# A change to a kernel

A Trainium2 kernel in Tile for eight cores. Each change is traced through the code before it is run; then its result is given, and at the end why.

## The reference

~~~python
import jax, jax.numpy as jnp
from jax import lax
import numpy as np
D_MODEL = 1024
BATCH = 1
SEQ = 512
DEPTH = 2
N_META = 16
BLOCK_Q = 128
N_HEADS_SB = 8
N_HEADS_FOX = 8
HEAD_DIM = D_MODEL // (N_HEADS_SB + N_HEADS_FOX)
D_SB = N_HEADS_SB * HEAD_DIM
D_FOX = N_HEADS_FOX * HEAD_DIM
D_IN_ATTN = 3 * D_SB + 3 * D_FOX + N_HEADS_FOX
D_FF = 2816
POOL_WINDOWS = (2, 4, 8, 16)
N_POOL_GROUPS = len(POOL_WINDOWS)
POOL_GROUP = D_MODEL // N_POOL_GROUPS
RMS_EPS = 1e-6
N_EVEN = (DEPTH + 1) // 2
N_ODD = DEPTH // 2
kernel_name = "hybrid_stickbreak_fox_pool_macaron"
def rms_norm(x, g):
    xf = x.astype(jnp.float32)
    y = xf * lax.rsqrt(jnp.mean(xf * xf, axis=-1, keepdims=True) + RMS_EPS)
    return (y * g.astype(jnp.float32)).astype(x.dtype)
def swiglu(h, w_in, w_out):
    u = h @ w_in
    gate, up = u[..., :D_FF], u[..., D_FF:]
    return (jax.nn.silu(gate) * up) @ w_out
def attn_mixer(h, w_in, b_f, w_out):
    B, L, _ = h.shape
    proj = h @ w_in
    offs = np.cumsum([0, D_SB, D_SB, D_SB, D_FOX, D_FOX, D_FOX])
    def heads(i, n):
        t = proj[..., offs[i]:offs[i + 1]]
        return t.reshape(B, L, n, HEAD_DIM).transpose(0, 2, 1, 3)
    qa, ka, va = heads(0, N_HEADS_SB), heads(1, N_HEADS_SB), heads(2, N_HEADS_SB)
    qb, kb, vb = heads(3, N_HEADS_FOX), heads(4, N_HEADS_FOX), heads(5, N_HEADS_FOX)
    f_logit = proj[..., offs[6]:]
    log_f = jax.nn.log_sigmoid(f_logit.astype(jnp.float32) + b_f.astype(jnp.float32))
    c = jnp.cumsum(log_f, axis=1).transpose(0, 2, 1)
    scale = HEAD_DIM ** -0.5
    starts = [0] + list(range(N_META, L, BLOCK_Q))
    ends = starts[1:] + [L]
    out_sb, out_fox = [], []
    for q0, q1 in zip(starts, ends):
        tpos = jnp.arange(q0, q1)[:, None]
        spos = jnp.arange(q1)[None, :]
        strict = spos < tpos
        causal = spos <= tpos
        z = jnp.einsum('bhqd,bhkd->bhqk', qa[:, :, q0:q1], ka[:, :, :q1]).astype(jnp.float32) * scale
        log_not = jnp.where(strict, jax.nn.log_sigmoid(-z), 0.0)
        rest = lax.cumsum(log_not, axis=3, reverse=True) - log_not
        a_w = jnp.where(strict, jnp.exp(jax.nn.log_sigmoid(z) + rest), 0.0)
        out_sb.append(jnp.einsum('bhqk,bhkd->bhqd', a_w.astype(va.dtype), va[:, :, :q1]))
        s = jnp.einsum('bhqd,bhkd->bhqk', qb[:, :, q0:q1], kb[:, :, :q1]).astype(jnp.float32) * scale
        s = s + c[:, :, q0:q1, None] - c[:, :, None, :q1]
        p = jax.nn.softmax(jnp.where(causal, s, -jnp.inf), axis=-1)
        out_fox.append(jnp.einsum('bhqk,bhkd->bhqd', p.astype(vb.dtype), vb[:, :, :q1]))
    o_sb = jnp.concatenate(out_sb, axis=2).transpose(0, 2, 1, 3).reshape(B, L, D_SB)
    o_fox = jnp.concatenate(out_fox, axis=2).transpose(0, 2, 1, 3).reshape(B, L, D_FOX)
    return jnp.concatenate([o_sb, o_fox], axis=-1) @ w_out
def pool_mixer(h, w_pool, scale):
    B, L, _ = h.shape
    hf = h.astype(jnp.float32).reshape(B, L, N_POOL_GROUPS, POOL_GROUP)
    cs0 = jnp.concatenate([jnp.zeros((B, 1, N_POOL_GROUPS, POOL_GROUP), jnp.float32),
                           jnp.cumsum(hf, axis=1)], axis=1)
    t = jnp.arange(L)
    pooled = []
    for g, w in enumerate(POOL_WINDOWS):
        cg = cs0[:, :, g]
        upper = cg[:, 1:]
        lower = jnp.concatenate([jnp.zeros((B, w - 1, POOL_GROUP), jnp.float32),
                                 cg[:, :L - w + 1]], axis=1)
        cnt = jnp.minimum(t + 1, w).astype(jnp.float32)[None, :, None]
        pooled.append((upper - lower) / cnt - hf[:, :, g])
    p = jnp.stack(pooled, axis=2).astype(h.dtype)
    y = jnp.einsum('blgc,gcd->blgd', p, w_pool).reshape(B, L, D_MODEL)
    return y * scale
def setup_float32(seed: int = 0) -> dict:
    key = jax.random.key(0)
    ks = jax.random.split(key, 20)
    f32 = jnp.float32
    nrm = lambda k, shp, s: jax.random.normal(k, shp, f32) * s
    return {
        "x": nrm(ks[0], (BATCH, SEQ, D_MODEL), 1.0),
        "meta_tokens": nrm(ks[1], (N_META, D_MODEL), 1.0),
        "g_ffn1": 1.0 + nrm(ks[2], (DEPTH, D_MODEL), 0.02),
        "w_ffn1_in": nrm(ks[3], (DEPTH, D_MODEL, 2 * D_FF), D_MODEL ** -0.5),
        "w_ffn1_out": nrm(ks[4], (DEPTH, D_FF, D_MODEL), D_FF ** -0.5),
        "g_mix": 1.0 + nrm(ks[5], (DEPTH, D_MODEL), 0.02),
        "g_ffn2": 1.0 + nrm(ks[6], (DEPTH, D_MODEL), 0.02),
        "w_ffn2_in": nrm(ks[7], (DEPTH, D_MODEL, 2 * D_FF), D_MODEL ** -0.5),
        "w_ffn2_out": nrm(ks[8], (DEPTH, D_FF, D_MODEL), D_FF ** -0.5),
        "w_attn_in": nrm(ks[9], (N_EVEN, D_MODEL, D_IN_ATTN), D_MODEL ** -0.5),
        "b_forget": 2.0 + nrm(ks[10], (N_EVEN, N_HEADS_FOX), 0.1),
        "w_attn_out": nrm(ks[11], (N_EVEN, D_SB + D_FOX, D_MODEL), (D_SB + D_FOX) ** -0.5),
        "w_pool": nrm(ks[12], (N_ODD, N_POOL_GROUPS, POOL_GROUP, POOL_GROUP), POOL_GROUP ** -0.5),
        "pool_scale": 1.0 + nrm(ks[13], (N_ODD, D_MODEL), 0.02),
        "g_final": 1.0 + nrm(ks[14], (D_MODEL,), 0.02),
    }
def reference_float32(x, meta_tokens, g_ffn1, w_ffn1_in, w_ffn1_out, g_mix, g_ffn2,
              w_ffn2_in, w_ffn2_out, w_attn_in, b_forget, w_attn_out,
              w_pool, pool_scale, g_final):
    B = x.shape[0]
    meta = jnp.broadcast_to(meta_tokens[None].astype(x.dtype), (B, N_META, D_MODEL))
    h = jnp.concatenate([meta, x], axis=1)
    for layer in range(DEPTH):
        h = h + 0.5 * swiglu(rms_norm(h, g_ffn1[layer]), w_ffn1_in[layer], w_ffn1_out[layer])
        u = rms_norm(h, g_mix[layer])
        i = layer // 2
        if layer % 2 == 0:
            h = h + attn_mixer(u, w_attn_in[i], b_forget[i], w_attn_out[i])
        else:
            h = h + pool_mixer(u, w_pool[i], pool_scale[i])
        h = h + 0.5 * swiglu(rms_norm(h, g_ffn2[layer]), w_ffn2_in[layer], w_ffn2_out[layer])
    return rms_norm(h, g_final)[:, N_META:]
_drawn_inputs = setup_float32
def setup_float32(seed=0):
    import zlib
    import numpy as np
    out = dict(_drawn_inputs(seed))
    spreads = {}
    factors = {'g_ffn1': 4.646,
     'g_mix': 3.177,
     'g_ffn2': 5.957,
     'b_forget': 49.592,
     'pool_scale': 18.685,
     'g_final': 8.22}
    for name, (base, spread) in spreads.items():
        noise = np.random.default_rng([zlib.crc32(name.encode()), seed]).standard_normal(out[name].shape)
        drawn = base * np.exp(spread * noise) if base else spread * noise
        out[name] = __import__('jax').numpy.asarray(drawn.astype(out[name].dtype))
    for name, factor in factors.items():
        out[name] = (out[name] * factor).astype(out[name].dtype)
    return out
def setup_inputs():
    return {k: jnp.asarray(v).astype(jnp.bfloat16) for k, v in setup_float32(0).items()}
def reference(**inputs):
    out = reference_float32(**{k: v.astype(jnp.float32) for k, v in inputs.items()})
    return jax.tree.map(lambda v: v.astype(jnp.bfloat16), out)
~~~

## The kernel

This version passes the check below. Parts that the changes do not touch are left out, as marked.

~~~python
from concourse import mybir
import concourse.bass as bass
G8 = [list(range(8))]
ACT = mybir.ActivationFunctionType
ALU = mybir.AluOpType
AX = mybir.AxisListType
BF = mybir.dt.bfloat16
F32 = mybir.dt.float32
TH = 264
OWN = 33
HALO = 15
EXT = OWN + HALO
# ... lines 13 to 18 stand in the diff
        "w_ffn1_out": (None, c8, None),
        "w_ffn2_out": (None, c8, None),
    }
class K:
    def __init__(self, tc, ins, outs):
        self.tc, self.nc, self.ins, self.out = tc, tc.nc, ins, outs[0]
        self.alt = 0
    def pt(self, shape, dt, name, tag=None):
        if tag is None:
            return self.ph.tile(shape, dt, name=name)
        return self.ph.tile(shape, dt, name=name, tag=tag, bufs=2)
    def phase(self, name):
        return self.tc.tile_pool(name=name, bufs=1, reuse_waits="tile")
# ... lines 32 to 37 stand in the diff
        pool = self.psx if aux else self.psm
        return pool.tile([128, n], dt, name=name, tag="x" if aux else "m")
    def evac(self, out, in_, scale=None):
        nc = self.nc
        self.alt ^= 1
        if self.alt:
            if scale is None:
                nc.scalar.copy(out, in_)
            else:
                nc.scalar.activation(out, in_, ACT.Copy, scale=scale)
        else:
            if scale is None:
                nc.vector.tensor_copy(out, in_)
            else:
                nc.vector.tensor_scalar(out, in_, scale, None, ALU.mult)
    def consts(self):
        nc = self.nc
        self.ident = self.sb([128, 128], BF, "ident")
        self.identf = self.sb([128, 128], F32, "identf")
        self.ones = self.sb([128, 128], BF, "ones")
        self.onesf = self.sb([128, 128], F32, "onesf")
        self.mones = self.sb([128, 128], BF, "mones")
        self.mtri = self.sb([128, 128], BF, "mtri")
# ... lines 61 to 68 stand in the diff
        nc.vector.memset(zero[:], 0.0)
        nc.vector.memset(self.ones[:], 1.0)
        nc.vector.memset(self.mones[:], -1.0)
        def sel(out, in_, fill, mult, step, op, base=0):
            g.affine_select(out[:], in_[:], [[step, 128]], op, fill, base=base, channel_multiplier=mult)
        sel(self.ident, zero, 1.0, 1, -1, ALU.not_equal)
        sel(self.identf, zero, 1.0, 1, -1, ALU.not_equal)
        sel(self.mtri, self.mones, 0.0, 1, -1, ALU.is_ge)
        sel(self.trif, self.onesf, 0.0, -1, 1, ALU.is_ge)
        sel(self.nm_sb, zero, NEG, -1, 1, ALU.is_gt)
# ... lines 79 to 186 stand in the diff
        nc = self.nc
        n = min(128, FF - 128 * m)
        s = self.sb([128, TH], BF, f"s{key}{m}", tag="sil")
        if tanh:
            t = self.sb([128, TH], F32, f"t{key}{m}", tag="tnh")
            nc.scalar.activation(t[0:n], gp[0:n, 0:TH], ACT.Tanh, scale=0.5)
            nc.vector.scalar_tensor_tensor(s[0:n], t[0:n], 1.0, gp[0:n, 0:TH], ALU.add, ALU.mult)
# ... lines 194 to 266 stand in the diff
            (recv,) = cc.sems
# ... lines 268 to 302 stand in the diff
    def qkv(self, h, hn):
        nc, wa = self.nc, self.wa
        out = []
        for k in range(2):
            p = self.ps(f"qk{h}{k}")
            for c in range(8):
                nc.tensor.matmul(p[:, 0:TH], wa[:, c, 128 * k:128 * k + 128], hn[:, :, c, :], start=c == 0, stop=c == 7)
            t = self.pt([128, TH], BF, f"qkT{h}{k}")
            self.evac(t[:], p[:, 0:TH], 0.125 if k == 0 else None)
            out.append(t)
        hc = self.pt([128, 8, TH], BF, f"hc{h}")
        for lo, eng in ((0, nc.vector), (5, nc.gpsimd)):
            hi = 5 if lo == 0 else 8
            eng.tensor_copy(hc[:, lo:hi, :].rearrange("p c (r j) -> p c r j", j=OWN), hn[:, :, lo:hi, :].rearrange("p r c j -> p c r j"))
        v = self.pt([128, 3, 128], BF, f"v{h}")
        fl = self.pt([128, 3], F32, f"fl{h}")
        nc.vector.memset(fl[:], 0.0)
        for i, (a, b) in enumerate(CH):
# ... lines 321 to 357 left out
    def attn(self, hq, hn):
# ... lines 359 to 373 left out
        for hk, i, s0, n in chunks:
            p, t0, W = zmm("z", hk, i, s0, n, True)
            sp = self.pt([128, TH], BF, f"sp{hq}{hk}{i}")
# ... lines 377 to 413 left out
        def fox2(i):
            _, t0, n, mx, pr = fx[i]
# ... lines 416 to 452 left out
        o = self.ps(f"ofx{hq}", aux=True)
        ch = [(hk, i, (b - a) * OWN, a * OWN if hk == hq else 0) for hk in range(hq + 1) for i, (a, b) in enumerate(CH)]
        for x, (hk, i, n, t0) in enumerate(ch):
            nc.tensor.matmul(o[64:128, t0:TH], self.v[hk][0:n, i, 64:128], pT[0:n, 3 * hk + i, t0:TH], start=x == 0, stop=x == nch - 1, skip_group_check=True)
        nc.vector.tensor_copy(self.oT[hq][64:128], o[64:128, 0:TH])
    def o_exchange(self, h):
        nc = self.nc
        ob = self.sb([128, 8, OWN], BF, f"ob{h}")
        with self.tc.collective(replica_groups=G8, shared_outs=[ob[:]], sems=1) as cc:
            (recv,) = cc.sems
            inc = cc.remote_dma_broadcast_einops(ob[:], self.oT[h][:].rearrange("p (s j) -> p s j", j=OWN), remote_sem=recv, rearrange="R p S f -> S p R f")
            cc.wait_inc(recv, inc, acquire=[ob[:]])
        self.ob[h] = ob
    def oproj(self, h):
        nc = self.nc
        ob = self.ob[h]
        p = self.ps(f"op{h}")
        for f in range(8):
# ... lines 471 to 491 stand in the diff
            w = float(2 << g)
            for k in range(2):
                nc.vector.tensor_scalar(self.rc[0][:, 2 * g + k, :], t1[:], w, None, ALU.min)
            nc.vector.memset(self.rc[1][:, 2 * g:2 * g + 2, :], 1.0 / w)
# ... lines 496 to 526 stand in the diff
        s16 = self.pt([128, 2, EXT], F32, f"s16{h}", tag="s16")
        def add(o, i, sh):
            lo = 2 * sh - 1
            nc.vector.tensor_tensor(o[:, :, lo:EXT], i[:, :, lo:EXT], i[:, :, lo - sh:EXT - sh], ALU.add)
        add(s2, u[:], 1)
        add(s4, s2[:, 2:8], 2)
        add(s8, s4[:, 2:6], 4)
        add(s16, s8[:, 2:4], 8)
        pm = self.pt([128, 8, OWN], F32, f"pm{h}", tag="pm")
        for g, s in enumerate((s2, s4, s8, s16)):
            nc.vector.tensor_tensor(pm[:, 2 * g:2 * g + 2], s[:, 0:2, HALO:EXT], self.rc[h][:, 2 * g:2 * g + 2], ALU.mult)
        pb = self.pt([128, 8, OWN], BF, f"pb{h}", tag="pb")
        nc.vector.tensor_tensor(pb[:], pm[:], u[:, :, HALO:EXT], ALU.subtract)
        p = self.ps(f"py{h}")
        for c in range(8):
            g, mo = c // 2, c % 2
            for k in range(2):
                nc.tensor.matmul(p[:, OWN * c:OWN * c + OWN], self.wp[:, g, k, 128 * mo:128 * mo + 128], pb[:, 2 * g + k, :], start=k == 0, stop=k == 1)
# ... lines 545 to 554 stand in the diff
        ft = self.sb([OWN, 1024], BF, f"ft{h}")
        self.evac(ft[:], p[0:OWN, :])
        e = self.pt([OWN, 8, 1024], BF, f"fe{h}")
        with self.tc.collective(replica_groups=G8, shared_outs=[e[:]], sems=1) as cc:
            (recv,) = cc.sems
            inc = cc.remote_dma_broadcast_einops(e[:], ft[:], remote_sem=recv, repeat="R p f -> S p R f")
            cc.wait_inc(recv, inc, acquire=[e[:]])
        o = self.out[0]
        if h == 0:
            nc.sync.dma_start(out=o[0:17], in_=e[16:33, 0, :])
            nc.sync.dma_start(out=o[17:248].rearrange("(r j) d -> j r d", j=OWN), in_=e[:, 1:8, :])
# ... lines 566 to 588 stand in the diff
        hn = self.hn[h]
        return lambda c: hn[:, :, c, :]
    def run(self):
        nc, tc = self.nc, self.tc
        E = mybir.EngineType
# ... lines 594 to 677 stand in the diff
~~~

## The check

Each version is built for the chip and then run in the instruction-level simulator with its race detector on. The run must end, and the outputs must be finite and agree with the reference within bounds. A version can fail by a data race, a semaphore race, a deadlock, NaN or inf, wrong values, a read of memory that it has not written, or a refusal by the build. The simulator fills memory that was never written with NaN and refuses most reads of bytes that still belong to an earlier tile. Tile gives a tile its slot at its first write; tiles of one tag take their slots in the order in which the code first writes them, while other ready work may be reordered; a deadlock over slots is found when the kernel is built.

## Change 1, to the kernel above

~~~diff
--- before.py
+++ after.py
@@ -13,6 +13,8 @@
 FF = 352
 CH = [(0, 3), (3, 6), (6, 8)]
 NEG = -1.0e30
+EPS_HI = 134 / 2.0 ** 27
+EPS_LO = 1.0e-6 - EPS_HI
 def input_shard_spec():
     c8 = ("core_a", "core_b", "hbm")
     return {
@@ -32,6 +34,8 @@
     def sb(self, shape, dt, name, tag=None, bufs=None):
         if tag is None:
             return self.one.tile(shape, dt, name=name)
+        if shape[-1] in (EXT, 8 * HALO, TH + HALO):
+            return self.ph.tile(shape, dt, name=name, tag=tag, bufs=2)
         return self.rot.tile(shape, dt, name=name, tag=tag)
     def ps(self, name, dt=F32, aux=False):
         n = 512 if dt == F32 else 1024
@@ -61,8 +65,11 @@
         self.trif = self.sb([128, 128], F32, "trif")
         self.nm_sb = self.sb([128, 128], BF, "nm_sb")
         self.nm_fx = self.sb([128, 128], BF, "nm_fx")
-        self.mhalf = self.sb([128, EXT], F32, "mhalf")
-        nc.vector.memset(self.mhalf[:], -0.5)
+        self.oinv = self.sb([128, 128], BF, "oinv")
+        nc.vector.memset(self.oinv[:], 1.0 / 1024.0)
+        self.eps = self.sb([1, 2, EXT], BF, "eps")
+        nc.vector.memset(self.eps[:, 0, :], EPS_HI)
+        nc.vector.memset(self.eps[:, 1, :], EPS_LO)
         zero = self.sb([128, 128], F32, "zero")
         g = nc.gpsimd
         nc.vector.memset(self.onesf[:], 1.0)
@@ -79,108 +86,93 @@
         sel(self.nm_fx, zero, NEG, 1, -1, ALU.is_ge)
     def load_vectors(self):
         nc, ins = self.nc, self.ins
-        vt = self.sb([64, 128], BF, "vt")
-        vecs = [ins["g_ffn1"][0], ins["g_ffn1"][1], ins["g_mix"][0], ins["g_mix"][1],
-                ins["g_ffn2"][0], ins["g_ffn2"][1], ins["pool_scale"][0], ins["g_final"]]
-        names = ["f10", "f11", "m0", "m1", "f20", "f21", "ps", "fin"]
-        for i, v in enumerate(vecs):
-            eng = nc.gpsimd if i % 2 else nc.scalar
-            eng.dma_start(out=vt[8 * i:8 * i + 8, :], in_=v.rearrange("(c p) -> c p", p=128))
+        self.vt = vt = self.sb([64, 128], BF, "vt")
+        self.vnames = ["f10", "f11", "m0", "m1", "f20", "f21", "ps", "fin"]
+        for i, n in enumerate(("g_ffn1", "g_mix", "g_ffn2")):
+            nc.scalar.dma_start(out=vt[16 * i:16 * i + 16, :], in_=ins[n].rearrange("l (c p) -> (l c) p", p=128))
+        nc.scalar.dma_start(out=vt[48:56, :], in_=ins["pool_scale"][0].rearrange("(c p) -> c p", p=128))
+        nc.scalar.dma_start(out=vt[56:64, :], in_=ins["g_final"].rearrange("(c p) -> c p", p=128))
+    def vectors(self):
+        nc = self.nc
         pv = self.ps("pv", BF, aux=True)
-        nc.tensor.transpose(pv[:, 0:64], vt[:], self.ident[0:64, 0:64])
+        nc.tensor.transpose(pv[:, 0:64], self.vt[:], self.ident[0:64, 0:64])
         gv = self.sb([128, 64], F32, "gv")
         nc.vector.tensor_copy(gv[:], pv[:, 0:64])
-        self.g = {n: gv[:, 8 * i:8 * i + 8] for i, n in enumerate(names)}
-    def win_load(self, name, layer, tag, split=1):
-        nc = self.nc
-        w = self.wp2.tile([128, 8, 704], BF, name=tag, tag="wi")
-        src = self.ins[name][layer].rearrange("(c p) f -> p c f", p=128)
+        self.g = {n: gv[:, 8 * i:8 * i + 8] for i, n in enumerate(self.vnames)}
+    def win_load(self, name, layer, tag, split=8):
+        nc = self.nc
+        w = self.wp3.tile([128, 8, 704], BF, name=tag, tag="wi")
+        src = self.ins[name][layer].rearrange("(c p) (t f) -> p c t f", p=128, t=2)
         step = 8 // split
-        for s in range(split):
-            cs = slice(s * step, s * step + step)
-            nc.sync.dma_start(out=w[:, cs, 0:FF], in_=src[:, cs, bass.ds(self.pid * FF, FF)])
-            nc.sync.dma_start(out=w[:, cs, FF:704], in_=src[:, cs, bass.ds(self.pid * FF + 2816, FF)])
-        return w
+        out = []
+        def piece(c):
+            def go():
+                nc.sync.dma_start(out=w[:, c, :].rearrange("p (t f) -> p t f", t=2), in_=src[:, c, :, bass.ds(self.pid * FF, FF)])
+            return w[0:1, c, 0:1], go
+        return w, [piece(c) for c in range(8)]
     def wout_load(self, name, layer, tag):
         nc = self.nc
-        w = self.wp2.tile([128, 3, 1024], BF, name=tag, tag="wo")
+        w = self.wp3.tile([128, 3, 1024], BF, name=tag, tag="wo")
         src = self.ins[name][layer]
-        nc.sync.dma_start(out=w[:, 0:2, :], in_=src[0:256].rearrange("(c p) f -> p c f", p=128))
-        nc.sync.dma_start(out=w[0:96, 2, :], in_=src[256:352])
-        return w
+        def piece(m):
+            n = min(128, FF - 128 * m)
+            def go():
+                nc.sync.dma_start(out=w[0:n, m, :], in_=src[128 * m:128 * m + n])
+            return w[0:1, m, 0:1], go
+        return w, [piece(m) for m in range(3)]
+    def pump(self, n=1):
+        for _ in range(n):
+            if self.loads:
+                touch, go = self.loads.pop(0)
+                self.nc.vector.memset(touch, 0.0)
+                go()
     def start(self):
         nc, ins = self.nc, self.ins
         x, meta = ins["x"][0], ins["meta_tokens"]
-        self.xt = [self.pt([88, 1024], BF, f"xt{i}") for i in range(6)]
-        nc.sync.dma_start(out=self.xt[0][0:16, :], in_=meta[:, :])
-        nc.sync.dma_start(out=self.xt[0][16:88, :], in_=x[0:72])
-        for i in range(1, 3):
-            nc.sync.dma_start(out=self.xt[i][:], in_=x[88 * i - 16:88 * i + 72])
-    def start2(self):
-        nc, ins = self.nc, self.ins
-        x, meta = ins["x"][0], ins["meta_tokens"]
-        for i in range(3, 6):
-            nc.sync.dma_start(out=self.xt[i][:], in_=x[88 * i - 16:88 * i + 72])
-        hcat = self.dram.tile([TH, 1024], BF, name="hcat")
-        nc.gpsimd.dma_start(out=hcat[0:16], in_=meta[:, :])
-        nc.gpsimd.dma_start(out=hcat[16:TH], in_=x[0:248])
-        self.ow = [self.pt([OWN, 1024], BF, f"ow{h}") for h in range(2)]
-        nc.sync.dma_start(out=self.ow[1][:], in_=x[bass.ds(self.pid * OWN + 248, OWN)])
-        nc.sync.dma_start(out=self.ow[0][:], in_=hcat[bass.ds(self.pid * OWN, OWN)])
-    def first_norm(self, h):
-        nc = self.nc
-        hn = self.pt([128, 8, TH], BF, f"hn0_{h}")
-        xn = []
-        for i in range(3):
-            t = self.xt[3 * h + i]
-            junk = self.pt([88, 1024], BF, f"junk{i % 2}")
-            ss = self.pt([88, 1], F32, f"ss{h}{i}")
-            if i % 2 == 0:
-                nc.scalar.activation(junk[:], t[:], ACT.Square, accum_out=ss[:])
-            else:
-                nc.vector.scalar_tensor_tensor(junk[:], t[:], 1.0, t[:], ALU.mult, ALU.mult, accum_out=ss[:])
-            rs = self.pt([88, 1], F32, f"rs{h}{i}")
-            self.rstd_pow(rs[:], ss[:])
-            n = self.pt([88, 1024], BF, f"xn{h}{i}")
-            nc.vector.tensor_scalar(n[:], t[:], rs[:], None, ALU.mult)
-            xn.append(n)
-        self.hn0[h] = hn
+        self.own = [self.sb([49, 1024], BF, "ownA"), self.sb([OWN, 1024], BF, "ownB")]
+        e = self.own[0]
+        nc.scalar.dma_start(out=e[0:16], in_=meta[:, :])
+        nc.sync.dma_start(out=e[16:32], in_=x[bass.ds(((self.pid + 7) & 7) * OWN + 17, 16)])
+        nc.sync.dma_start(out=e[32:49], in_=x[bass.ds(self.pid * OWN, 17)])
+        nc.sync.dma_start(out=self.own[1][:], in_=x[bass.ds(self.pid * OWN + 248, OWN)])
+    def selector(self):
+        nc = self.nc
+        si = self.sb([49, OWN], mybir.dt.int32, "si")
+        nc.gpsimd.iota(si[:], [[-1, OWN]], base=0, channel_multiplier=1)
+        sf = self.sb([49, OWN], F32, "sf")
+        nc.vector.tensor_copy(sf[:], si[:])
+        pi = self.sb([128, 8], mybir.dt.int32, "pi")
+        nc.gpsimd.iota(pi[:], [[1, 8]], base=0, channel_multiplier=0)
+        pq = self.sb([128, 8], F32, "pq")
+        nc.vector.tensor_copy(pq[:], pi[:])
+        self.pf = self.sb([128, 1], F32, "pf")
+        nc.vector.tensor_copy(self.pf[:], pq[:, bass.ds(self.pidv, 1)])
+        off = self.sb([128, 1], F32, "off")
+        nc.vector.tensor_scalar(off[:], self.pf[:], 1.0, 16.0, ALU.min, ALU.mult)
+        self.sel = self.sb([49, OWN], BF, "sel")
+        nc.vector.tensor_scalar(self.sel[:], sf[:], off[0:49], None, ALU.is_equal)
+    def own_res(self, h):
+        nc = self.nc
+        r = self.sb([128, 8, EXT], F32, f"hres{h}")
+        p = self.ps(f"owp{h}", aux=True)
         for c in range(8):
-            p = self.ps(f"xtp{h}{c}", BF, aux=True)
-            for i in range(3):
-                nc.tensor.transpose(p[:, 88 * i:88 * i + 88], xn[i][:, 128 * c:128 * c + 128], self.ident[0:88, 0:88])
-            if c % 2:
-                nc.scalar.activation(hn[:, c, :], p[:, 0:TH], ACT.Copy, scale=self.g["f10"][:, c:c + 1])
-            else:
-                nc.vector.tensor_scalar(hn[:, c, :], p[:, 0:TH], self.g["f10"][:, c:c + 1], None, ALU.mult)
-    def own_res(self):
-        nc = self.nc
-        self.h = []
-        for h in range(2):
-            r = self.sb([128, 8, EXT], F32, f"hres{h}")
-            p = self.ps(f"owp{h}", BF, aux=True)
-            for c in range(8):
-                o = 34 * c
-                nc.tensor.transpose(p[:, o:o + OWN], self.ow[h][:, 128 * c:128 * c + 128], self.ident[0:OWN, 0:OWN])
-            nc.vector.tensor_copy(r[:, :, HALO:EXT], p[:, 0:272].rearrange("p (c j) -> p c j", j=34)[:, :, 0:OWN])
-            self.h.append(r)
-    def rstd_pow(self, out, in_):
-        nc = self.nc
-        nc.vector.tensor_scalar(out, in_, 1.0 / 1024.0, 1e-6, ALU.mult, ALU.add)
-        nc.gpsimd.tensor_tensor(out, out, self.mhalf[0:out.shape[0], 0:out.shape[1]], ALU.pow)
-    def rstd(self, key, n, in_):
+            s = self.sel[:] if h == 0 else self.ident[0:OWN, 0:OWN]
+            nc.tensor.matmul(p[:, OWN * c:OWN * c + OWN], self.own[h][:, 128 * c:128 * c + 128], s, start=True, stop=True)
+        nc.vector.tensor_copy(r[:, :, HALO:EXT], p[:, 0:TH].rearrange("p (c j) -> p c j", j=OWN))
+        self.h.append(r)
+    def warm(self, n):
+        p = self.ps("warm")
+        for _ in range(n):
+            self.nc.tensor.matmul(p[:, 0:512], self.ones[:], self.wz[:], start=True, stop=True)
+    def rstd(self, key, n, v):
         nc = self.nc
         I32 = mybir.dt.int32
-        v = self.sb([128, n], F32, f"rv{key}", tag=f"rv{n}")
-        i = self.sb([128, n], I32, f"ri{key}", tag=f"ri{n}")
         y = self.sb([128, n], F32, f"ry{key}", tag=f"ry{n}")
         t = self.sb([128, n], F32, f"rt{key}", tag=f"rt{n}")
-        nc.vector.tensor_scalar(v[:], in_, 1.0 / 1024.0, 1e-6, ALU.mult, ALU.add)
-        nc.vector.tensor_scalar(i[:], v[:].bitcast(I32), 1, None, ALU.logical_shift_right)
-        nc.vector.tensor_scalar(y[:].bitcast(I32), i[:], -1.0, float(0x5F3759DF), ALU.mult, ALU.add)
+        nc.vector.tensor_scalar(y[:].bitcast(I32), v.bitcast(I32), -0.5, float(0x5F3759DF), ALU.mult, ALU.add)
         for _ in range(2):
             nc.vector.scalar_tensor_tensor(t[:], y[:], -0.5, y[:], ALU.mult, ALU.mult)
-            nc.vector.tensor_tensor(t[:], t[:], v[:], ALU.mult)
+            nc.vector.tensor_tensor(t[:], t[:], v, ALU.mult)
             nc.vector.scalar_tensor_tensor(y[:], t[:], 1.5, y[:], ALU.add, ALU.mult)
         return y
     def glu(self, key, act, m, gp, up, tanh):
@@ -194,73 +186,79 @@
         else:
             nc.scalar.activation(s[0:n], gp[0:n, 0:TH], ACT.Silu)
         nc.vector.tensor_tensor(act[0:n, m, :], s[0:n], up[0:n, 0:TH], ALU.mult)
-    def ffn_first(self, key, hn, w, act):
-        nc = self.nc
-        ps = [(self.ps(f"g{key}{m}"), self.ps(f"u{key}{m}")) for m in range(3)]
-        for c in range(8):
-            for m in range(3):
-                n = min(128, FF - 128 * m)
-                for dst, off in zip(ps[m], (0, FF)):
+    def ffn(self, key, rhs, w, wo, ext=None, tanh=False):
+        nc = self.nc
+        lo = 0 if ext is None else HALO
+        act = self.sb([128, 3, TH + lo], BF, f"act{key}", tag=f"act{lo}")
+        if ext == 0:
+            nc.gpsimd.memset(act[:, :, 0:HALO], 0.0)
+        elif ext == 1:
+            nc.gpsimd.tensor_copy(act[0:96, :, 0:HALO], self.act0[0:96, :, TH:TH + HALO])
+            nc.gpsimd.tensor_copy(act[96:128, 0:2, 0:HALO], self.act0[96:128, 0:2, TH:TH + HALO])
+        self.act0 = act
+        for m in range(3):
+            n = min(128, FF - 128 * m)
+            gp, up = self.ps(f"g{key}{m}"), self.ps(f"u{key}{m}")
+            for dst, off in ((gp, 0), (up, FF)):
+                for c in range(8):
                     o = off + 128 * m
-                    nc.tensor.matmul(dst[0:n, 0:TH], w[:, c, o:o + n], hn[:, c, :], start=c == 0, stop=c == 7)
-        for m in range(3):
-            self.glu(key, act, m, ps[m][0], ps[m][1], False)
-    def ffn(self, key, rhs, w, wo, ext=None, tanh=False, first=None):
-        nc = self.nc
-        act = self.sb([128, 3, TH], BF, f"act{key}", tag="act")
-        if first is not None:
-            self.ffn_first(key, first, w, act)
+                    nc.tensor.matmul(dst[0:n, 0:TH], w[:, c, o:o + n], rhs(c), start=c == 0, stop=c == 7)
+                if off == 0:
+                    yield
+            self.glu(key, act[:, :, lo:TH + lo], m, gp, up, tanh)
             yield
-        else:
-            for m in range(3):
-                n = min(128, FF - 128 * m)
-                gp, up = self.ps(f"g{key}{m}"), self.ps(f"u{key}{m}")
-                for dst, off in ((gp, 0), (up, FF)):
-                    for c in range(8):
-                        o = off + 128 * m
-                        nc.tensor.matmul(dst[0:n, 0:TH], w[:, c, o:o + n], rhs(c), start=c == 0, stop=c == 7)
-                    if off == 0:
-                        yield
-                self.glu(key, act, m, gp, up, tanh)
-                yield
-        if ext is None:
-            P = self.sb([128, 8, 8, OWN], BF, f"P{key}", tag="P")
-            off = 0
-        else:
-            P = ext
-            off = HALO
-        self.P[key] = P
+        w_ = OWN + lo
+        self.P[key] = P = [self.sb([128, 8, 4, w_], BF, f"P{key}{k}", tag=f"P{k}{w_}") for k in range(2)]
         for f in range(8):
             op = self.ps(f"o{key}{f}")
             for m in range(3):
                 n = min(128, FF - 128 * m)
-                nc.tensor.matmul(op[:, 0:TH], wo[0:n, m, 128 * f:128 * f + 128], act[0:n, m, :], start=m == 0, stop=m == 2)
-            self.evac(P[:, :, f, off:off + OWN], op[:, 0:TH].rearrange("p (r j) -> p r j", j=OWN), 0.25 if tanh else 0.5)
+                nc.tensor.matmul(op[:, 0:TH + lo], wo[0:n, m, 128 * f:128 * f + 128], act[0:n, m, :], start=m == 0, stop=m == 2)
+            a = op[:, 0:TH + lo]
+            src = bass.AP(a.tensor, a.offset, [a.ap[0], [OWN, 8], [1, w_]])
+            self.evac(P[f // 4][:, :, f % 4, :], src, 0.25 if tanh else 0.5)
+            if f == 3:
+                self.Q[key] = [self.reduce(key + "0", P[0], w_)]
+            if f == 7:
+                self.Q[key].append(self.reduce(key + "1", P[1], w_))
             yield
     def reduce(self, key, P, n):
-        q = self.sb([128, 8 * n], BF, f"q{key}", tag=f"q{n}")
+        q = self.sb([128, 4 * n], BF, f"q{key}", tag=f"q{key[-1]}{n}")
         src = P[:].rearrange("p s c j -> p s (c j)")
         with self.tc.collective(replica_groups=G8, shared_outs=[q[:]], shared_ins=[P[:]], sems=1) as cc:
             (recv,) = cc.sems
             inc = cc.remote_dma_broadcast_einops(q[:], src, remote_sem=recv, reduce="R p S f -> S p f", op=ALU.add)
             cc.wait_inc(recv, inc, acquire=[q[:]], acquire_for_writing=[P[:]])
         return q[:].rearrange("p (c j) -> p c j", j=n)
-    def norm_rstd(self, key, h, lo):
+    def mean_start(self, key, n):
+        nc = self.nc
+        sp = self.ps(f"ssp{key}", aux=True)
+        for e in range(2):
+            nc.tensor.matmul(sp[:, 0:n], self.ones[0:1, :], self.eps[0:1, e, 0:n], start=e == 0, stop=False, skip_group_check=True)
+        return sp
+    def absorb(self, key, h, Q, g, lo):
         nc = self.nc
         n = EXT - lo
         sq = self.sb([128, 8, n], BF, f"sq{key}", tag=f"sq{n}")
-        nc.scalar.activation(sq[:], h[:, :, lo:EXT], ACT.Square)
-        sp = self.ps(f"ssp{key}", aux=True)
+        hg = self.sb([128, 8, n], F32, f"hg{key}", tag=f"hg{n}")
+        for k in range(2):
+            c = slice(4 * k, 4 * k + 4)
+            if Q is not None:
+                nc.vector.tensor_tensor(h[:, c, lo:EXT], h[:, c, lo:EXT], Q[k], ALU.add)
+            nc.scalar.activation(sq[:, c], h[:, c, lo:EXT], ACT.Square)
+        nc.vector.tensor_tensor(hg[:], h[:, :, lo:EXT], g.unsqueeze(2).to_broadcast([128, 8, n]), ALU.mult)
+        return sq, hg
+    def normed(self, key, sq, hg, out):
+        nc = self.nc
+        n = sq.shape[2]
+        sp = self.mean_start(key, n)
         for c in range(8):
-            nc.tensor.matmul(sp[:, 0:n], self.ones[:], sq[:, c, :], start=c == 0, stop=c == 7)
-        return self.rstd(key, n, sp[:, 0:n])
+            nc.tensor.matmul(sp[:, 0:n], self.oinv[:], sq[:, c, :], start=False, stop=c == 7, skip_group_check=True)
+        rs = self.rstd(key, n, sp[:, 0:n])
+        nc.vector.tensor_tensor(out, hg[:], rs[:].unsqueeze(1).to_broadcast([128, 8, n]), ALU.mult)
     def norm(self, key, h, g, lo, out):
-        nc = self.nc
-        n = EXT - lo
-        hg = self.sb([128, 8, n], F32, f"hg{key}", tag=f"hg{n}")
-        nc.vector.tensor_tensor(hg[:], h[:, :, lo:EXT], g.unsqueeze(2).to_broadcast([128, 8, n]), ALU.mult)
-        rs = self.norm_rstd(key, h, lo)
-        nc.vector.tensor_tensor(out, hg[:], rs[:].unsqueeze(1).to_broadcast([128, 8, n]), ALU.mult)
+        sq, hg = self.absorb(key, h, None, g, lo)
+        self.normed(key, sq, hg, out)
     def gather(self, key, mine, n, tag="hn"):
         e = self.sb([128, 8, n], BF, f"e{key}", tag=f"{tag}{n}")
         with self.tc.collective(replica_groups=G8, shared_outs=[e[:]], sems=1) as cc:
@@ -268,35 +266,49 @@
             inc = cc.remote_dma_broadcast_einops(e[:], mine, remote_sem=recv, repeat="R p f -> S p R f")
             cc.wait_inc(recv, inc, acquire=[e[:]])
         return e
-    def norm_gather(self, key, h, g, halo=False):
-        nc = self.nc
-        n = 8 * OWN + (8 * HALO if halo else 0)
-        mine = self.sb([128, n], BF, f"mine{key}", tag=f"mine{n}")
-        self.norm(key, h, g, HALO, mine[:, 0:8 * OWN].rearrange("p (c j) -> p c j", j=OWN))
+    def norm_gather(self, key, h, g, pre=None, halo=False):
+        nc = self.nc
+        n = 8 * OWN
+        sq, hg = pre or self.absorb(key, h, None, g, HALO)
+        mine = self.sb([128, n], BF, f"mine{key}", tag="mine")
+        self.normed(key, sq, hg, mine[:].rearrange("p (c j) -> p c j", j=OWN))
+        e = self.gather(key, mine[:], n)
         if halo:
-            nc.gpsimd.tensor_copy(mine[:, 8 * OWN:n].rearrange("p (c j) -> p c j", j=HALO), h[:, :, EXT - HALO:EXT])
-        e = self.gather(key, mine[:], n)
-        v = e[:, :, 0:8 * OWN].rearrange("p r (c j) -> p r c j", j=OWN)
-        return e, v
+            hm = self.sb([128, 8 * HALO], BF, f"hm{key}", tag="hm")
+            nc.vector.tensor_copy(hm[:].rearrange("p (c j) -> p c j", j=HALO), h[:, :, EXT - HALO:EXT])
+            self.es[key[-1]] = self.gather("h" + key, hm[:], 8 * HALO, tag="eh")
+        return e[:].rearrange("p r (c j) -> p r c j", j=OWN)
     def upd(self, h, q, lo):
         self.nc.vector.tensor_tensor(h[:, :, lo:EXT], h[:, :, lo:EXT], q, ALU.add)
     def attn_weights(self):
         nc = self.nc
         src = self.ins["w_attn_in"][0].rearrange("(c p) f -> p c f", p=128)
-        wa = self.sb([128, 8, 385], BF, "wa")
-        for k, b in enumerate((0, 1536, 512, 2048, 1024, 2560)):
-            nc.sync.dma_start(out=wa[:, :, 64 * k:64 * k + 64], in_=src[:, :, bass.ds(self.pid * 64 + b, 64)])
-        nc.sync.dma_start(out=wa[:, :, 384:385], in_=src[:, :, bass.ds(self.pid + 3072, 1)])
-        self.wa = wa
-        wo = self.sb([128, 8, 1024], BF, "wo")
+        self.wa = wa = self.sb([128, 8, 385], BF, "wa")
+        def piece(k, b, n, m):
+            def go():
+                nc.sync.dma_start(out=wa[:, :, k:k + n], in_=src[:, :, bass.ds(self.pid * m + b, n)])
+            return wa[0:1, 0, k:k + 1], go
+        out = [piece(64 * k, b, 64, 64) for k, b in enumerate((0, 1536, 512, 2048, 1024, 2560))]
+        out.append(piece(384, 3072, 1, 1))
+        return out
+    def attn_wo(self):
+        nc = self.nc
+        self.wo = wo = self.sb([128, 8, 1024], BF, "wo")
         so = self.ins["w_attn_out"][0]
-        nc.sync.dma_start(out=wo[0:64], in_=so[0:512].rearrange("(r p) f -> p r f", p=64))
-        nc.sync.dma_start(out=wo[64:128], in_=so[512:1024].rearrange("(r p) f -> p r f", p=64))
-        self.wo = wo
-        bfb = self.sb([128, 1], BF, "bfb")
-        nc.sync.dma_start(out=bfb[:], in_=self.ins["b_forget"][0:1, bass.ds(self.pid, 1)].to_broadcast([128, 1]))
+        def piece(k, r):
+            def go():
+                a = 512 * k + 64 * r
+                nc.sync.dma_start(out=wo[64 * k:64 * k + 64, r:r + 2], in_=so[a:a + 128].rearrange("(r p) f -> p r f", p=64))
+            return wo[64 * k:64 * k + 1, r, 0:1], go
+        return [piece(k, r) for k in range(2) for r in range(0, 8, 2)]
+    def attn_bias(self):
+        nc = self.nc
+        self.bfb = self.sb([128, 1], BF, "bfb")
+        nc.sync.dma_start(out=self.bfb[:], in_=self.ins["b_forget"][0:1, bass.ds(self.pid, 1)].to_broadcast([128, 1]))
+    def attn_setup(self):
+        nc = self.nc
         self.bf = self.sb([128, 1], F32, "bf")
-        nc.vector.tensor_copy(self.bf[:], bfb[:])
+        nc.vector.tensor_copy(self.bf[:], self.bfb[:])
         self.valid = self.sb([128, 3], F32, "valid")
         nc.vector.memset(self.valid[:], 1.0)
         nc.gpsimd.affine_select(self.valid[:, 2:3], self.valid[:, 2:3], [[0, 1]], ALU.is_gt, 0.0, base=66, channel_multiplier=-1)
@@ -471,21 +483,20 @@
             for r in range(8):
                 nc.tensor.matmul(p[:, OWN * f:OWN * f + OWN], self.wo[:, r, 128 * f:128 * f + 128], ob[:, r, :], start=r == 0, stop=r == 7)
         self.upd(self.h[h], p[:, 0:TH].rearrange("p (c j) -> p c j", j=OWN), HALO)
+    def pool_w(self):
+        nc = self.nc
+        self.wp = wp = self.sb([128, 4, 2, 256], BF, "wp")
+        def go():
+            nc.sync.dma_start(out=wp[:], in_=self.ins["w_pool"][0].rearrange("g (k p) d -> p g k d", p=128))
+        return [(wp[0:1, 0, 0, 0:1], go)]
     def pool_setup(self):
         nc = self.nc
-        wp = self.sb([128, 4, 2, 256], BF, "wp")
-        nc.sync.dma_start(out=wp[:], in_=self.ins["w_pool"][0].rearrange("g (k p) d -> p g k d", p=128))
-        self.wp = wp
         t1 = self.sb([128, OWN], F32, "t1")
         ti = self.sb([128, OWN], mybir.dt.int32, "ti")
         nc.gpsimd.iota(ti[:], [[1, OWN]], base=1, channel_multiplier=0)
         nc.vector.tensor_copy(t1[:], ti[:])
-        pf = self.sb([128, 1], F32, "pf")
-        pi = self.sb([128, 8], mybir.dt.int32, "pi")
-        nc.gpsimd.iota(pi[:], [[1, 8]], base=0, channel_multiplier=0)
-        pq = self.sb([128, 8], F32, "pq")
-        nc.vector.tensor_copy(pq[:], pi[:])
-        nc.vector.tensor_scalar(pf[:], pq[:, bass.ds(self.pidv, 1)], float(OWN), None, ALU.mult)
+        pf = self.sb([128, 1], F32, "pf33")
+        nc.vector.tensor_scalar(pf[:], self.pf[:], float(OWN), None, ALU.mult)
         nc.vector.tensor_scalar(t1[:], t1[:], pf[:], None, ALU.add)
         self.rc = [self.sb([128, 8, OWN], F32, f"rc{h}") for h in range(2)]
         for g in range(4):
@@ -496,31 +507,20 @@
         nc.vector.reciprocal(self.rc[0][:], self.rc[0][:])
     def pool_bufs(self):
         nc = self.nc
-        self.P2 = [self.pt([128, 8, 8, EXT], BF, f"P2_{h}") for h in range(2)]
         self.hz = self.pt([128, 2, 9, 8 * HALO], BF, "hz")
-        nc.vector.memset(self.P2[0][:, 0, :, 0:HALO], 0.0)
         nc.vector.memset(self.h[0][:, :, 0:HALO], 0.0)
+        nc.gpsimd.memset(self.hz[:, 0, 0, :], 0.0)
     def halo_res(self, h, e):
         nc = self.nc
-        n = 8 * OWN
         z = self.hz
-        if h == 0:
-            nc.gpsimd.memset(z[:, 0, 0, :], 0.0)
-        nc.gpsimd.tensor_copy(z[:, h, 1:9, :], e[:, :, n:n + 8 * HALO])
+        nc.gpsimd.tensor_copy(z[:, h, 1:9, :], e[:])
         if h == 0:
             nc.gpsimd.tensor_copy(z[:, 1, 0, :], z[:, 0, 8, :])
         nc.vector.tensor_copy(self.h[h][:, :, 0:HALO], z[:, h, bass.ds(self.pidv, 1), :].rearrange("p o (c j) -> p (o c) j", j=HALO))
-    def halo_part(self, h):
-        nc = self.nc
-        P = self.P2[h]
-        nc.gpsimd.tensor_copy(P[:, 1:8, 0:4, 0:HALO], P[:, 0:7, 0:4, OWN:EXT])
-        nc.vector.tensor_copy(P[:, 1:8, 4:8, 0:HALO], P[:, 0:7, 4:8, OWN:EXT])
-        if h == 0:
-            nc.gpsimd.tensor_copy(self.P2[1][:, 0, :, 0:HALO], P[:, 7, :, OWN:EXT])
-    def pool(self, h):
+    def pool(self, h, pre):
         nc = self.nc
         u = self.pt([128, 8, EXT], F32, f"u{h}", tag="u")
-        self.norm(f"pl{h}", self.h[h], self.g["m1"], 0, u[:])
+        self.normed(f"pl{h}", pre[0], pre[1], u[:])
         s2 = self.pt([128, 8, EXT], F32, f"s2{h}", tag="s2")
         s4 = self.pt([128, 6, EXT], F32, f"s4{h}", tag="s4")
         s8 = self.pt([128, 4, EXT], F32, f"s8{h}", tag="s8")
@@ -545,10 +545,10 @@
         y = self.pt([128, 8, OWN], F32, f"y{h}", tag="y")
         nc.vector.tensor_tensor(y[:], p[:, 0:TH].rearrange("p (c j) -> p c j", j=OWN), self.g["ps"].unsqueeze(2).to_broadcast([128, 8, OWN]), ALU.mult)
         self.upd(self.h[h], y[:], HALO)
-    def final(self, h):
+    def final(self, h, pre):
         nc = self.nc
         fo = self.sb([128, 8, OWN], BF, f"fo{h}")
-        self.norm(f"fin{h}", self.h[h], self.g["fin"], HALO, fo[:])
+        self.normed(f"fin{h}", pre[0], pre[1], fo[:])
         p = self.ps(f"fp{h}", BF, aux=True)
         for c in range(8):
             nc.tensor.transpose(p[0:OWN, 128 * c:128 * c + 128], fo[:, c, :], self.ident[:])
@@ -566,23 +566,22 @@
         else:
             nc.sync.dma_start(out=o[248:512].rearrange("(r j) d -> j r d", j=OWN), in_=e[:])
     def post(self, key, h, g, halo=False, ext=False):
+        lo = 0 if ext else HALO
+        pre = self.absorb(key, self.h[h], self.Q[key], self.g["m1" if ext else g], lo)
+        yield
         if ext:
-            self.halo_part(h)
-            q = self.reduce(key, self.P[key], EXT)
-        else:
-            q = self.reduce(key, self.P[key], OWN)
+            self.pool(h, pre)
+            yield
+            pre = None
+        self.hn[h] = self.norm_gather(g + key, self.h[h], self.g[g], pre=pre, halo=halo)
         yield
-        self.upd(self.h[h], q, 0 if ext else HALO)
-        if ext:
-            self.pool(h)
-        self.es[h], self.hn[h] = self.norm_gather(key, self.h[h], self.g[g], halo=halo)
-        yield
-    def weave(self, main, side, plan):
+    def weave(self, main, side, plan, pump={}):
         step = 0
         for _ in main:
             step += 1
             for _ in range(plan.get(step, 0)):
                 next(side, None)
+            self.pump(pump.get(step, 0))
         for _ in side:
             pass
     def rhs(self, h):
@@ -594,84 +593,83 @@
         self.pid = nc.sync.partition_id()
         self.pidv = nc.vector.partition_id()
         self.qT, self.kT, self.v, self.fl, self.nl, self.cb = {}, {}, {}, {}, {}, {}
-        self.hn0, self.hn, self.es, self.P, self.ob = {}, {}, {}, {}, {}
+        self.hn0, self.hn, self.es, self.P, self.Q, self.ob = {}, {}, {}, {}, {}, {}
         with tc.manual_schedule(engines={E.PE, E.SP, E.Activation, E.DVE, E.Pool}):
             self.body()
     def body(self):
         nc, tc = self.nc, self.tc
-        with self.phase("ph0") as self.ph:
-            self.start()
-            self.consts()
-            self.load_vectors()
-            w1i = self.win_load("w_ffn1_in", 0, "w1i", split=4)
-            self.start2()
-            w1o = self.wout_load("w_ffn1_out", 0, "w1o")
-            self.attn_weights()
-            w2i = self.win_load("w_ffn2_in", 0, "w2i")
-            w2o = self.wout_load("w_ffn2_out", 0, "w2o")
-            self.oT = [self.sb([128, TH], BF, f"oT{h}") for h in range(2)]
-            self.first_norm(0)
-            fa = self.ffn("a0", None, w1i, w1o, first=self.hn0[0])
-            next(fa)
-            self.first_norm(1)
-            for _ in fa:
-                pass
-            xa = self.post("a0", 0, "m0")
-            next(xa)
-            self.own_res()
-            self.pool_setup()
-            self.weave(self.ffn("a1", lambda c: self.hn0[1][:, c, :], w1i, w1o), xa, {5: 1})
-        w3i = self.win_load("w_ffn1_in", 1, "w3i")
-        w3o = self.wout_load("w_ffn1_out", 1, "w3o")
+        NP = {8: 1, 9: 1, 10: 1, 11: 1, 12: 1, 13: 1}
+        self.h = []
+        self.start()
+        w1i, p1i = self.win_load("w_ffn1_in", 0, "w1i")
+        for _, go in p1i:
+            go()
+        self.load_vectors()
+        self.consts()
+        self.selector()
+        self.attn_bias()
+        self.vectors()
+        w1o, p1o = self.wout_load("w_ffn1_out", 0, "w1o")
+        w2i, p2i = self.win_load("w_ffn2_in", 0, "w2i")
+        w2o, p2o = self.wout_load("w_ffn2_out", 0, "w2o")
+        w3i, p3i = self.win_load("w_ffn1_in", 1, "w3i")
+        w3o, p3o = self.wout_load("w_ffn1_out", 1, "w3o")
+        self.loads = p1o + self.attn_weights() + p2i + p2o + self.attn_wo() + p3i + p3o + self.pool_w()
+        self.oT = [self.sb([128, TH], BF, f"oT{h}") for h in range(2)]
+        self.own_res(0)
+        self.hn[0] = self.norm_gather("fa", self.h[0], self.g["f10"])
+        self.pump(3)
+        self.own_res(1)
+        self.hn[1] = self.norm_gather("fb", self.h[1], self.g["f10"])
+        self.weave(self.ffn("a0", self.rhs(0), w1i, w1o), iter(()), {}, {2: 2, 3: 1, 4: 1, 5: 1, 6: 1, 7: 1, 8: 1, 9: 1, 10: 1, 11: 1, 12: 1, 13: 1})
+        self.attn_setup()
+        xa = self.post("a0", 0, "m0")
+        self.weave(self.ffn("a1", self.rhs(1), w1i, w1o), xa, {4: 1, 5: 1}, NP)
+        w4i, p4i = self.win_load("w_ffn2_in", 1, "w4i")
+        w4o, p4o = self.wout_load("w_ffn2_out", 1, "w4o")
+        self.loads += p4i + p4o
         with self.phase("ph1") as self.ph:
             xb = self.post("a1", 1, "m0")
-            next(xb)
-            self.weave(self.attn(0, self.hn[0]), xb, {3: 1})
+            self.weave(self.attn(0, self.hn[0]), xb, {2: 1, 3: 1}, {3: 2, 4: 2, 5: 2})
             self.o_exchange(0)
+            self.pool_setup()
             at = self.attn(1, self.hn[1])
             next(at)
             next(at)
+            self.pump(4)
             self.oproj(0)
-            _, self.hn[0] = self.norm_gather("b0", self.h[0], self.g["f20"])
+            self.hn[0] = self.norm_gather("b0", self.h[0], self.g["f20"])
             next(at)
             next(at)
-            self.weave(self.ffn("c0", self.rhs(0), w2i, w2o, tanh=True), at, {1: 1, 2: 1, 3: 1, 4: 1, 5: 1, 6: 2})
+            self.weave(self.ffn("c0", self.rhs(0), w2i, w2o, tanh=True), at, {1: 1, 2: 1, 3: 1, 4: 1, 5: 1, 6: 2}, NP)
             self.o_exchange(1)
         with self.phase("ph2") as self.ph:
             self.pool_bufs()
             xa = self.post("c0", 0, "f11", halo=True)
-            next(xa)
             self.oproj(1)
-            _, self.hn[1] = self.norm_gather("b1", self.h[1], self.g["f20"])
-            self.weave(self.ffn("c1", self.rhs(1), w2i, w2o), xa, {1: 1})
-            self.halo_res(0, self.es[0])
-            w4i = self.win_load("w_ffn2_in", 1, "w4i")
-            w4o = self.wout_load("w_ffn2_out", 1, "w4o")
+            self.hn[1] = self.norm_gather("b1", self.h[1], self.g["f20"])
+            self.weave(self.ffn("c1", self.rhs(1), w2i, w2o), xa, {1: 1, 2: 1}, NP)
+            self.halo_res(0, self.es["0"])
             xb = self.post("c1", 1, "f11", halo=True)
-            next(xb)
-            self.weave(self.ffn("d0", self.rhs(0), w3i, w3o, ext=self.P2[0]), xb, {5: 1})
-            self.halo_res(1, self.es[1])
+            self.weave(self.ffn("d0", self.rhs(0), w3i, w3o, ext=0), xb, {4: 1, 5: 1}, NP)
+            self.halo_res(1, self.es["1"])
             xa = self.post("d0", 0, "f21", ext=True)
-            next(xa)
-            self.weave(self.ffn("d1", self.rhs(1), w3i, w3o, ext=self.P2[1]), xa, {5: 1})
+            self.weave(self.ffn("d1", self.rhs(1), w3i, w3o, ext=1), xa, {4: 1, 5: 1, 9: 1}, NP)
             xb = self.post("d1", 1, "f21", ext=True)
-            next(xb)
-            self.weave(self.ffn("e0", self.rhs(0), w4i, w4o), xb, {5: 1})
+            self.weave(self.ffn("e0", self.rhs(0), w4i, w4o), xb, {4: 1, 5: 1, 9: 1}, NP)
         with self.phase("ph3") as self.ph:
-            q = self.reduce("e0", self.P["e0"], OWN)
             step = 0
             for _ in self.ffn("e1", self.rhs(1), w4i, w4o):
                 step += 1
+                if step == 4:
+                    pre = self.absorb("e0", self.h[0], self.Q["e0"], self.g["fin"], HALO)
                 if step == 5:
-                    self.upd(self.h[0], q, HALO)
-                    self.final(0)
-            q = self.reduce("e1", self.P["e1"], OWN)
-            self.upd(self.h[1], q, HALO)
-            self.final(1)
+                    self.final(0, pre)
+            pre = self.absorb("e1", self.h[1], self.Q["e1"], self.g["fin"], HALO)
+            self.final(1, pre)
 def kernel(tc, ins, outs):
     k = K(tc, ins, outs)
     with tc.sbuf_pool(name="one", bufs=1) as k.one, tc.sbuf_pool(name="rot", bufs=2) as k.rot, \
-            tc.sbuf_pool(name="wp2", bufs=2) as k.wp2, \
-            tc.tile_pool(name="dram", bufs=1, space=bass.MemoryType.DRAM) as k.dram, \
+            tc.sbuf_pool(name="wp3", bufs=3) as k.wp3, \
             tc.psum_pool(name="psm", bufs=6) as k.psm, tc.psum_pool(name="psx", bufs=2) as k.psx:
         k.run()
~~~

### Trace

1. The diff in order.
 - Constants: `EPS_HI`, `EPS_LO`.
 - `sb`: tagged tiles whose last dimension is 48, 120 or 279 move to the phase pool, bufs=2.
 - `consts`: `mhalf` goes; `oinv` and `eps` [1,2,48] come.
 - `load_vectors`/`vectors`: one `vt` tile, fewer DMAs.
 - Weight loads: pool `wp3`, pieces with a `touch` memset, issued by `pump`.
 - `start`, `selector`, `own_res`: `own[0]` [49,1024], `own[1]` [33,1024], a selection matrix `sel` [49,33]; the replicated first norm goes and a gathered norm replaces it.
 - `rstd`: reads the PSUM mean directly.
 - `ffn`: `act` carries a halo, P is two halves, reductions are issued at f==3 and f==7.
 - `absorb`/`normed`/`norm_gather`, halo gather `eh`, `attn_weights` in pieces, `pool`, `final`, `post`, `weave` and `body` are reordered.

2. Epsilon and mean. 134 fits in eight significant bits, so `EPS_HI` = 9.984e-7 is exact in bf16, and `EPS_LO` is about 1.6e-9. `mean_start` writes `sp[:, 0:n]` with `start=e == 0`, then adds the low part, and eight `oinv` matmuls add sum/1024. The first matmul clears the bits over the bank, as the Trainium skill's PSUM page states, and the later ones add. `ones[0:1]` and `eps[0:1]` are both written by memsets in `consts`. Closed.

3. `rstd`. Is the magic step legal and accurate? One tensor input is in PSUM and the output is in SBUF. Integer bits times -0.5 plus 0x5F3759DF rounds in fp32 to steps of about 128, a tiny relative change before two Newton steps. `tensor_tensor(t[:], t[:], v, ...)` has only one PSUM input. It holds.

4. Weights. Queue lengths: p1o 3, wa 7, p2i 8, p2o 3, wo 8, p3i 8, p3o 3, wp 1 = 41, then p4 adds 11 = 52. `pump(3)` issues all of w1o. The a0 plan issues 2+11 = 13, reaching 16, so wa (through 10) is ready. a1 issues 6, reaching 22, so w2i and w2o (through 21) are ready. attn(0) issues up to 6, reaching 28, and `pump(4)` reaches 32, so wo (through 29) precedes `oproj(0)`. The yields of `attn` are partly left out, but the main body calls it about eleven times. c0 reaches 38, c1 44, covering w3o (40) and wp (41). d0 reaches 50 and d1 52, before e0. Every weight is issued before its reader.

5. Slots of `wi`: w1i, w2i and w3i fill three; the first w4i write comes in c1, after a1 last read w1i. The `touch` memset takes that slot and the DMA follows it as a write after a write. No cycle is seen here.

6. Slots of `hn264`, bufs=2: fa, fb, m0a0 (on fa, after a0), m0a1 (on fb, after a1), b0, b1, f11c0 (on b0, after c0), f11c1 (on b1, during d0, c1 done), f21d0, f21d1. Each replaced tile has had its last reader issued. `rhs` binds `hn` when it is called, so a later assignment to `self.hn` does not alter a running `ffn`. Closed.

7. Halo in `ffn`. For d0, `act[:, :, 0:15]` is zero. For d1 it copies columns 264:279 of d0's tile, tokens 249..263. The source AP `[OWN, 8], [1, w_]` gives r=0: 0..47, r=3: 99..146, r=7: 231..278, inside 279 columns. 279 fp32 is 1116 bytes, inside one bank. The rows 96:128 of chunk 2 are neither copied nor read by the K=96 matmul. Correct.

8. Residual halo. `hm` is copied after `absorb` updated `h`; `es[key[-1]]` for "f11c0" is `es["0"]`, which the body reads. `hz[:, 0, 0]` is zeroed in `pool_bufs`, the rest before its read. Closed.

9. `start`, row map of `own[0]`, core p: rows 0..15 meta; rows 16..31 from `x[((p+7)&7)*33 + 17 ...]`; rows 32..48 `x[33p : 33p+17]`. The core's first-half tokens are concatenated positions 33p..33p+32, that is x[33p-16 .. 33p+16], with meta where the index is negative.

10. `selector`: `iota` gives k - j; `off` = min(p,1)*16; `sel[k,j]` is 1 where k - j == off. Does it pick the right rows?
 - p=1: off 16, rows 16..48. Rows 16..31 are x[17..32], rows 32..48 x[33..49]. Needed: x[17..49]. Right.
 - p=4: rows 16..31 are x[116..131], rows 32..48 x[132..148]. Needed: x[116..148]. Right.
 - p=7: rows 16..31 are x[215..230], rows 32..48 x[231..247]. Right.
 - p=0: off 0, rows 0..32. Rows 0..15 are meta, right. Rows 16..31 come from (0+7)&7 = 7, 7*33+17 = 248, so they are x[248..263]. Row 32 is x[0]. Needed at j=16..32: x[0..16].

11. Can anything repair p=0? Its needed rows are 0..15 and 32..48, two shifts (0 and 16), while `sel` has a single `off` for all j. `own_res(0)` multiplies by `self.sel[:]` alone, and nothing later rewrites `hres0[:, :, HALO:EXT]` except additions. So core 0 holds x[248..263] and x[0] at positions 16..32 in place of x[0..16].

12. Effect: `final` writes `o[0:17]` from `e[16:33, 0, :]`, exactly those positions of rank 0. Output rows 0..16 are computed from other tokens' residuals; row 16 carries x[0]. The keys and values of those positions are wrong for all later attention too. All values are finite, since all 49 rows are written by DMAs.

13. Other failures first? `pq[:, bass.ds(self.pidv, 1)]` keeps the former form. The GpSimd copies touch only SBUF. `warm` reads an undefined `self.wz`, but no line calls it. The added third weight slot costs 11264+6144 = 17408 bytes per partition, against the removed first-phase tiles; no total can be formed.

14. Weighing: loads, slots, halo and mean close. The selection on core 0 fails on every schedule and spoils seventeen output rows with finite numbers. The forecast is wrong values; a refusal by the build remains a small possibility.

Verdict before the run: it gives wrong values (chance of passing: 4 in 100).

### Result

The version gave wrong values.

~~~text
AssertionError: relative error 3.047726e-01 > 2e-2
assert 0.30477259109980204 < 0.02
~~~

## Trying a fix

Steps 10 to 12 found it: the message's 0.3048 against 2e-2 fits core 0 carrying x[248..263] and x[0] at positions 16..32. There, columns 0..15 of `sel` need offset 0 and columns 16..32 need 16, which one `off` cannot supply.

~~~diff
--- before.py
+++ after.py
@@ -151,5 +151,6 @@
         nc.vector.tensor_scalar(off[:], self.pf[:], 1.0, 16.0, ALU.min, ALU.mult)
         self.sel = self.sb([49, OWN], BF, "sel")
-        nc.vector.tensor_scalar(self.sel[:], sf[:], off[0:49], None, ALU.is_equal)
+        nc.vector.tensor_scalar(self.sel[:, 0:16], sf[:, 0:16], off[0:49], None, ALU.is_equal)
+        nc.vector.tensor_scalar(self.sel[:, 16:OWN], sf[:, 16:OWN], 16.0, None, ALU.is_equal)
     def own_res(self, h):
         nc = self.nc
~~~

Core 0 now takes rows 0..15 and 32..48, which are meta and x[0..16]; the other cores keep rows 16..48, since their `off` is 16 already. The two writes cover all 33 columns, add no tile and no space, and every column holds a single 1. The remaining risk is a second numeric fault hidden under the error of 0.3048, though epsilon, halo and residual paths recount cleanly. A pass is likely. Chance of passing: 90 in 100.

The patched version passed the check.

The patched version passed, so the two column ranges of `sel` cure the fault in this check; it was not run on a chip. Each core still has one product per 128 columns in `own_res(0)`, and no order is added. The try's "one `off` cannot supply" holds only for one value in all rows: `off` is a `[128, 1]` tile and could differ by row. Nothing of the change is given up.

## Why change 1 failed

The rule is arithmetic: a selection matrix with one shift can pick only consecutive rows, and on core 0 the needed rows of `own[0]` are not consecutive. Before the change, `hcat` joined meta and x in DRAM, and `hcat[bass.ds(self.pid * OWN, OWN)]` read consecutive rows on each core, core 0 included. A chip would compute the same wrong rows (not run), since no timing is involved.

The trace in hindsight. The forecast was right. Step 10 decided it by working out core 0, step 11 named the missing second shift, and step 12 followed it to `o[0:17]`. The row maps for cores 1, 4 and 7 recount correctly, as do the queue totals 41 and 52 and the 17408 bytes. Step 4 rests partly on left-out yields of `attn`: without the six loads pumped in attn(0), the count before `oproj(0)` would be 26, short of the 29 that `wo` needs. The pass of the patched version, which leaves that plan alone, settles this doubt, along with the space doubt in step 13, as far as this check reaches.

To carry over. When a per-core shifted load with a wrapped index replaces a concatenated buffer, map source rows to positions on core 0 as well as a middle and the last core, and check that one offset can serve every row.
